# A change to a kernel

A Trainium2 kernel in Tile for eight cores. Each change is traced through the code before it is run; then its result is given, and at the end why.

## The inputs

From the reference program:

~~~python
D_MODEL = 1024
BATCH = 1
SEQ = 256
DEPTH = 2
EPS = 1e-6
D_FF = 4 * D_MODEL
CONV_CH = D_MODEL // 2
CONV_WIDTH = 31
ATTN_HEAD_DIM = 64
ATTN_HEADS = (D_MODEL // 2) // ATTN_HEAD_DIM
ATTN_WIDTH = ATTN_HEADS * ATTN_HEAD_DIM
MOBA_BLOCK = 256
MOBA_TOP_K = 3
MOBA_Q_CHUNK = 32
AB_IN_WIDTH = 2 * CONV_CH + 3 * ATTN_WIDTH
AB_OUT_WIDTH = CONV_CH + ATTN_WIDTH
LRU_WIDTH = D_MODEL
LRU_HEADS = 8
LRU_BLOCK = LRU_WIDTH // LRU_HEADS
LRU_CONV_WIDTH = 4
LRU_C = 8.0
N_EVEN = (DEPTH + 1) // 2
N_ODD = DEPTH // 2
kernel_name = "hybrid_conformer_moba_rglru_block"
_drawn_inputs = setup_float32
def setup_float32(seed: int = 0) -> dict:
    key = jax.random.key(0)
    ks = iter(jax.random.split(key, 32))
    f32 = jnp.float32
    def nrm(shape, fan_in):
        return jax.random.normal(next(ks), shape, f32) * (fan_in ** -0.5)
    def gain(shape):
        return 1.0 + 0.02 * jax.random.normal(next(ks), shape, f32)
    def bias(shape):
        return 0.01 * jax.random.normal(next(ks), shape, f32)
    x = jax.random.normal(next(ks), (BATCH, SEQ, D_MODEL), f32)
    a_c = jax.random.uniform(next(ks), (N_ODD, LRU_WIDTH), f32, 0.9, 0.999)
    a_base = a_c ** (1.0 / LRU_C)
    lam = jnp.log(a_base) - jnp.log1p(-a_base)
    return {
        "x": x,
        "mix_norm": gain((DEPTH, D_MODEL)),
        "mlp_norm": gain((DEPTH, D_MODEL)),
        "w_up": nrm((DEPTH, D_MODEL, D_FF), D_MODEL),
        "w_down": nrm((DEPTH, D_FF, D_MODEL), D_FF),
        "ab_w_in": nrm((N_EVEN, D_MODEL, AB_IN_WIDTH), D_MODEL),
        "ab_conv_w": nrm((N_EVEN, CONV_WIDTH, CONV_CH), CONV_WIDTH),
        "ab_ln_g": gain((N_EVEN, CONV_CH)),
        "ab_ln_b": bias((N_EVEN, CONV_CH)),
        "ab_w_out": nrm((N_EVEN, AB_OUT_WIDTH, D_MODEL), AB_OUT_WIDTH),
        "c_w_in": nrm((N_ODD, D_MODEL, 2 * LRU_WIDTH), D_MODEL),
        "c_conv_w": nrm((N_ODD, LRU_CONV_WIDTH, LRU_WIDTH), LRU_CONV_WIDTH),
        "c_conv_b": bias((N_ODD, LRU_WIDTH)),
        "c_w_r": nrm((N_ODD, LRU_HEADS, LRU_BLOCK, LRU_BLOCK), LRU_BLOCK),
        "c_b_r": bias((N_ODD, LRU_HEADS, LRU_BLOCK)),
        "c_w_i": nrm((N_ODD, LRU_HEADS, LRU_BLOCK, LRU_BLOCK), LRU_BLOCK),
        "c_b_i": bias((N_ODD, LRU_HEADS, LRU_BLOCK)),
        "c_lambda": lam,
        "c_w_out": nrm((N_ODD, LRU_WIDTH, D_MODEL), LRU_WIDTH),
        "final_norm": gain((D_MODEL,)),
    }
def setup_float32(seed=0):
    import zlib
    import numpy as np
    out = dict(_drawn_inputs(seed))
    spreads = {}
    factors = {'mix_norm': 2.85,
     'ab_ln_g': 14.1,
     'ab_ln_b': 27.884,
     'c_conv_b': 23.405,
     'c_b_r': 64.0,
     'c_b_i': 81.824,
     'final_norm': 23.476,
     'mlp_norm': 5.207}
    for name, (base, spread) in spreads.items():
        noise = np.random.default_rng([zlib.crc32(name.encode()), seed]).standard_normal(out[name].shape)
        drawn = base * np.exp(spread * noise) if base else spread * noise
        out[name] = __import__('jax').numpy.asarray(drawn.astype(out[name].dtype))
    for name, factor in factors.items():
        out[name] = (out[name] * factor).astype(out[name].dtype)
    return out
def setup_inputs():
    return {k: jnp.asarray(v).astype(jnp.bfloat16) for k, v in setup_float32(0).items()}
~~~

## The kernel

This version passes the check below. Lines that stand in the diff are not repeated here, as marked.

~~~python
from concourse import mybir
import concourse.bass as bass
from concourse.masks import make_identity
AF = mybir.ActivationFunctionType
OP = mybir.AluOpType
AX = mybir.AxisListType
BF = mybir.dt.bfloat16
F32 = mybir.dt.float32
MESH = ("core_a", "core_b", "hbm")
GROUPS = [list(range(8))]
EPS = 1e-6
LOG_SET = "natural_log_exp_and_others"
def input_shard_spec():
    return {
        "w_up": (None, None, MESH),
        "w_down": (None, MESH, None),
        "ab_conv_w": (None, None, MESH),
        "ab_w_out": (None, None, "hbm"),
        "c_w_out": (None, None, "hbm"),
        "c_conv_w": (None, None, MESH),
        "c_conv_b": (None, MESH),
        "c_w_r": (None, MESH, None, None),
        "c_b_r": (None, MESH, None),
        "c_w_i": (None, MESH, None, None),
        "c_b_i": (None, MESH, None),
        "c_lambda": (None, MESH),
    }
def kernel(tc, ins, outs):
    with tc.sbuf_pool(name="sb", bufs=1) as sb, tc.psum_pool(name="ps", bufs=1) as psp:
        with tc.manual_schedule():
            body(tc, ins, outs, sb, psp)
def body(tc, ins, outs, sb, psp):
# ... lines 33 to 42 stand in the diff
        return psp.tile(shape, dt, name=name, tag="bank%d" % b)
# ... lines 44 to 60 stand in the diff
    xo = st([64, 512], BF, "xo")
    nc.sync.dma_start(out=xo[:], in_=ins["x"][0, bass.ds((pid // 2) * 64, 64), bass.ds(half * 512, 512)])
    wo0 = st([128, 8, 512], BF, "wo0")
    for h in (1, 0):
        for q in range(2):
            nc.sync.dma_start(
                out=wo0[:, 4 * h + 2 * q : 4 * h + 2 * q + 2, :],
                in_=ins["ab_w_out"][0, 512 * h : 512 * h + 512, :].rearrange("(p b) c -> p b c", b=4)[:, 2 * q : 2 * q + 2, :],
            )
    prC = st([8, 128], BF, "prC")
    nc.sync.dma_start(out=prC[0:4, :], in_=ins["c_conv_w"][0])
    for r, nm in ((4, "c_conv_b"), (7, "c_lambda")):
        nc.sync.dma_start(out=prC[r : r + 1, :], in_=ins[nm][:, :])
    for r, nm in ((5, "c_b_r"), (6, "c_b_i")):
        nc.sync.dma_start(out=prC[r : r + 1, :], in_=ins[nm][:, 0, :])
    wup = [st([128, 8, 512], BF, "wup%d" % i) for i in range(2)]
    wdn = [st([128, 4, 1024], BF, "wdn%d" % i) for i in range(2)]
    cwi = st([128, 8, 2, 128], BF, "cwi")
    wri = st([128, 2, 128], BF, "wri")
    wo1 = st([128, 8, 512], BF, "wo1")
    gf = st([128, 256], BF, "gf")
    gate_n = [0]
    def gate(t):
        P.memset(t, 0.0)
    def load_up(i, k0):
        nc.sync.dma_start(out=wup[i][:, k0 : k0 + 2, :], in_=ins["w_up"][i, 128 * k0 : 128 * k0 + 256, :].rearrange("(k p) c -> p k c", p=128))
    def load_dn(i, f):
        nc.sync.dma_start(out=wdn[i][:, f, :], in_=ins["w_down"][i, 128 * f : 128 * f + 128, :])
    def load_cwi():
        csrc = ins["c_w_in"][0].rearrange("(k p) (g c) -> p k g c", p=128, g=2)
        for g in (1, 0):
            for q in range(2):
                nc.sync.dma_start(out=cwi[:, 4 * q : 4 * q + 4, g, :], in_=csrc[:, 4 * q : 4 * q + 4, g, bass.ds(pid * 128, 128)])
        nc.sync.dma_start(out=wri[:, 0, :], in_=ins["c_w_r"][0, 0])
        nc.sync.dma_start(out=wri[:, 1, :], in_=ins["c_w_i"][0, 0])
    def load_wo1():
        for q in range(4):
            nc.sync.dma_start(out=wo1[:, 2 * q : 2 * q + 2, :], in_=ins["c_w_out"][0, 256 * q : 256 * q + 256, :].rearrange("(r p) c -> p r c", p=128))
    def load_gf():
        for q in range(4):
            nc.sync.dma_start(
# ... lines 102 to 109 stand in the diff
    yar = st([128, 4, 64], BF, "yar")
    xg = [st([128, 4, 64], BF, "xg%d" % i) for i in range(2)]
    hx = [[st([128, 8, 2, 64], BF, "hx%d_%d" % (i, p)) for p in range(2)] for i in range(2)]
    dn = [[st([128, 8, 2, 32], BF, "dn%d_%d" % (i, p)) for p in range(4)] for i in range(2)]
    dr = [[st([128, 8, 2, 32], BF, "dr%d_%d" % (i, p)) for p in range(4)] for i in range(2)]
    x2b = st([128, 8, 32], BF, "x2b")
    cx = st([128, 4, 8, 2, 32], BF, "cx")
    r2 = st([128, 32], F32, "r2")
    rb2 = st([128, 8, 32], F32, "rb2")
# ... lines 119 to 126 stand in the diff
        def send(dst, src, pat, kind="rearrange", **kw):
            send_to(dst[:], sem_of[id(dst)], src, pat, kind, **kw)
        def send_to(dst, s, src, pat, kind="rearrange", **kw):
            inc = cc.remote_dma_broadcast_einops(dst, src, remote_sem=s, **{kind: pat}, **kw)
            cc.wait_inc(s, inc, acquire=[dst])
        idb = st([128, 128], BF, "idb")
        make_identity(nc, idb[:])
        onesb = st([128, 128], BF, "onesb")
# ... lines 135 to 215 stand in the diff
            id2[:].unsqueeze(1).broadcast_to([128, 16, 64]),
            prBT[:, 0:16].unsqueeze(2).broadcast_to([128, 16, 64]),
            op=OP.mult,
# ... lines 219 to 227 stand in the diff
        rbx = st([128, 256], F32, "rbx")
        S.copy(rbx[:], prb[:])
        pqk = bank([128, 256], F32, 4, "pqk")
        for k in range(8):
            T.matmul(pqk[:], win[:, k, 2:4, :], xt[:, k, :], start=(k == 0), stop=(k == 7))
        psc = bank([128, 384], F32, 5, "psc")
        gt = st([64, 256], F32, "gt")
        V.tensor_tensor(gt[:], pvg[64:128, :], rbx[64:128, :], op=OP.mult)
        S.activation(gt[:], gt[:], AF.Tanh, scale=0.5)
        vt = st([64, 256], F32, "vt")
# ... lines 238 to 245 stand in the diff
        T.matmul(psc[:, 128:384], idb[:], bias[:, 128:384], start=False, stop=False, skip_group_check=True)
        pv = bank([128, 2, 64], F32, 2, "pv")
        for i in range(2):
            for k in range(8):
                T.matmul(pv[:, i, :], xt[:, k, 128 * i : 128 * i + 128], win[:, k, 4, :], start=(k == 0), stop=(k == 7))
# ... lines 251 to 265 stand in the diff
        pe = st([128, 384], BF, "pe")
        sl = (slice(0, 128), slice(128, 384))
# ... lines 268 to 347 stand in the diff
                k, c, p = ks[n]
                T.matmul(
                    pz[f][:],
                    wup[i][:, k, 128 * f : 128 * f + 128],
                    hx[i][p][:, c::2, k % 2, :],
                    start=(n == 0),
                    stop=(n == 7),
                )
# ... lines 356 to 524 stand in the diff
            V.tensor_copy(
# ... lines 526 to 569 stand in the diff
~~~

## The check

Each version is built for the chip and then run in the instruction-level simulator with its race detector on. The run must end, and the outputs must be finite and agree with the reference within bounds. A version can fail by a data race, a semaphore race, a deadlock, NaN or inf, wrong values, a read of memory that it has not written, or a refusal by the build. The simulator fills memory that was never written with NaN and refuses most reads of bytes that still belong to an earlier tile. Tile gives a tile its slot at its first write; tiles of one tag take their slots in the order in which the code first writes them, while other ready work may be reordered; a deadlock over slots is found when the kernel is built. The race detector takes semaphore waits and drains, with what follows from them, as order. Queue order serves between TensorE's matmuls and transposes, except in the row-tile case below; on another engine it does not order a compute instruction's write after an earlier compute instruction's read, whatever the distance. It also counts as data races, when nothing orders them, two engines on one PSUM bank and 32-partition quadrant, reads included; two matmuls from different row tiles of one tiling mode into one bank and quadrant; and two Pool instructions in which different Q7 cores both read or both write the same 16 partitions, the cores being counted from each operand's start partition. A wait on an engine's compute instruction covers its earlier compute instructions. Most reads of SBUF or PSUM bytes last written under another tensor's name are refused, padding included.

## Change 1, to the kernel above

~~~diff
--- before.py
+++ after.py
@@ -33,10 +33,6 @@
     nc = tc.nc
     V, S, P, T = nc.vector, nc.scalar, nc.gpsimd, nc.tensor
     out = outs[0]
-    pid = nc.sync.partition_id()
-    half = pid % 2
-    pidv = nc.vector.partition_id()
-    halfv = pidv % 2
     def st(shape, dt, name):
         return sb.tile(shape, dt, name=name)
     def bank(shape, dt, b, name):
@@ -44,17 +40,22 @@
     xs = st([128, 2, 1024], BF, "xs")
     nc.sync.dma_start(out=xs[:, 0, :], in_=ins["x"][0, 0:128, :])
     nc.scalar.dma_start(out=xs[:, 1, :], in_=ins["x"][0, 128:256, :])
+    S.preload_act_table_set("exp_and_others")
     prA = st([16, 128], BF, "prA")
-    nc.sync.dma_start(out=prA[:], in_=ins["mix_norm"][:, :].rearrange("a (k p) -> (a k) p", p=128))
+    nc.scalar.dma_start(out=prA[:], in_=ins["mix_norm"][:, :].rearrange("a (k p) -> (a k) p", p=128))
     prB = st([32, 128], BF, "prB")
     V.memset(prB[:], 0.0)
     nc.scalar.dma_start(out=prB[0:15, :], in_=ins["ab_conv_w"][0, 0:30, :].rearrange("(j two) c -> j (two c)", two=2))
     nc.scalar.dma_start(out=prB[15:16, 0:64], in_=ins["ab_conv_w"][0, 30:31, :])
+    pid = nc.sync.partition_id()
+    half = pid % 2
+    pidv = nc.vector.partition_id()
+    halfv = pidv % 2
     win = st([128, 8, 5, 64], BF, "win")
     wsrc = ins["ab_w_in"][0].rearrange("(k p) (g c) -> p k g c", p=128, g=5)
     for g in (1, 0, 2, 3, 4):
         nc.sync.dma_start(out=win[:, :, g, :], in_=wsrc[:, :, g, bass.ds(pid * 64, 64)])
-    nc.scalar.dma_start(out=prB[16:32, :], in_=ins["mlp_norm"][:, :].rearrange("a (k p) -> (a k) p", p=128))
+    nc.sync.dma_start(out=prB[16:32, :], in_=ins["mlp_norm"][:, :].rearrange("a (k p) -> (a k) p", p=128))
     lnp = st([128, 2, 4], BF, "lnp")
     nc.sync.dma_start(out=lnp[:, 0, :], in_=ins["ab_ln_g"][0].rearrange("(p b) -> p b", b=4))
     nc.sync.dma_start(out=lnp[:, 1, :], in_=ins["ab_ln_b"][0].rearrange("(p b) -> p b", b=4))
@@ -102,8 +103,6 @@
                 out=gf[32 * q : 32 * q + 32, :],
                 in_=ins["final_norm"][256 * q : 256 * q + 256].partition_broadcast(32),
             )
-    load_up(0, 0)
-    load_up(0, 2)
     zc = st([64, 4, 2, 64], BF, "zc")
     ya = st([64, 4, 2, 64], BF, "ya")
     zcr = st([128, 4, 64], BF, "zcr")
@@ -119,8 +118,8 @@
     yc = st([128, 4, 2, 64], BF, "yc")
     ycr = st([128, 8, 64], BF, "ycr")
     fo = st([128, 256], BF, "fo")
-    fr = st([128, 8, 256], BF, "fr")
-    shared = [zcr, yar, *hx[0], *hx[1], *dr[0], *dr[1], rb2, ycr, fr, cx]
+    fr = [st([64, 8, 256], BF, "fr%d" % h) for h in range(2)]
+    shared = [zcr, yar, *hx[0], *hx[1], *dr[0], *dr[1], rb2, ycr, *fr, cx]
     with tc.collective(replica_groups=GROUPS, shared_outs=[t[:] for t in shared], sems=len(shared) + 3) as cc:
         sem_of = {id(t): s for t, s in zip(shared, cc.sems)}
         cx_sems = cc.sems[len(shared) - 1 :]
@@ -135,81 +134,84 @@
         V.memset(onesb[:], 1.0)
         wrm = st([128, 512], BF, "wrm")
         V.memset(wrm[:], 0.0)
-        pwm = bank([128, 512], F32, 7, "pwm")
+        nwarm = [0]
         def warm(n, cols=256):
+            nwarm[0] += 1
+            pwm = bank([128, 512], F32, 7, "pwm%d" % nwarm[0])
             for _ in range(n):
                 T.matmul(pwm[:, 0:cols], onesb[:], wrm[:, 0:cols], start=True, stop=True)
-        onesf = st([128, 128], F32, "onesf")
-        V.memset(onesf[:], 1.0)
-        onel = st([128, 128], BF, "onel")
-        V.memset(onel[:], 1.0 / 512)
         epst = st([128, 1], F32, "epst")
         V.memset(epst[:], EPS)
         nhalf = st([128, 2], F32, "nhalf")
         V.memset(nhalf[:], -0.5)
+        quart = st([128, 1], F32, "quart")
+        V.memset(quart[:], 0.25)
         stab = st([128, 8], F32, "stab")
         for h in range(8):
             V.memset(stab[:, h : h + 1], 2.0 ** -(h + 1))
-        z2 = st([128, 288], BF, "z2")
-        V.memset(z2[:], 0.0)
-        xp = st([128, 260], BF, "xp")
-        V.memset(xp[:], 0.0)
         slope = st([128, 1], F32, "slope")
         V.tensor_copy(slope[:], stab[:, bass.ds(pidv, 1)])
-        dist = st([128, 384], F32, "dist")
-        P.iota(dist[:, 0:128], [[1, 128]], base=0, channel_multiplier=-1, allow_small_or_imprecise_dtypes=True)
-        P.iota(dist[:, 128:384], [[1, 256]], base=-128, channel_multiplier=-1, allow_small_or_imprecise_dtypes=True)
-        warm(10)
         idf = st([128, 128], F32, "idf")
         V.tensor_copy(idf[:], idb[:])
         id2 = st([128, 64], F32, "id2")
         V.tensor_scalar(id2[0:64, :], idf[0:64, 0:64], 0.5, None, op0=OP.mult)
         V.tensor_scalar(id2[64:128, :], idf[64:128, 64:128], 0.5, None, op0=OP.mult)
+        dist = st([128, 384], F32, "dist")
+        P.iota(dist[:, 0:128], [[1, 128]], base=0, channel_multiplier=-1, allow_small_or_imprecise_dtypes=True)
+        P.iota(dist[:, 128:384], [[1, 256]], base=-128, channel_multiplier=-1, allow_small_or_imprecise_dtypes=True)
         bias0 = st([128, 384], BF, "bias0")
         V.tensor_scalar(bias0[:], dist[:], slope[:], None, op0=OP.mult)
         bias = st([128, 384], BF, "bias")
         P.affine_select(bias[:, 0:128], bias0[:, 0:128], [[-1, 128]], OP.is_ge, -1e30, base=0, channel_multiplier=1)
         P.affine_select(bias[:, 128:384], bias0[:, 128:384], [[-1, 256]], OP.is_ge, -1e30, base=128, channel_multiplier=1)
-        S.preload_act_table_set("exp_and_others")
+        onesf = st([128, 128], F32, "onesf")
+        P.memset(onesf[:], 1.0)
+        onel = st([128, 128], BF, "onel")
+        P.memset(onel[:], 1.0 / 512)
+        z2 = st([128, 288], BF, "z2")
+        P.memset(z2[:], 0.0)
+        xp = st([128, 260], BF, "xp")
+        P.memset(xp[:], 0.0)
         ssq = st([128, 2], F32, "ssq")
         junk0 = st([128, 1024], BF, "junk0")
         junk1 = st([128, 1024], BF, "junk1")
-        S.activation(junk0[:], xs[:, 0, :], AF.Square, scale=1.0 / 32, accum_out=ssq[:, 0:1])
         V.scalar_tensor_tensor(
             junk1[:], xs[:, 1, :], 1.0 / 1024, xs[:, 1, :], op0=OP.mult, op1=OP.mult, accum_out=ssq[:, 1:2]
         )
-        px = [bank([128, 4, 256], BF, q, "px%d" % q) for q in range(2)]
-        def xpose(q, i):
-            for k in range(4):
-                T.transpose(px[q][:, k, 128 * i : 128 * i + 128], xs[:, i, 128 * (4 * q + k) : 128 * (4 * q + k) + 128], idb[:])
-        xpose(0, 0)
+        S.activation(junk0[:], xs[:, 0, :], AF.Square, scale=1.0 / 32, accum_out=ssq[:, 0:1])
+        pxb = [bank([128, 3, 256], BF, b, "px%d" % b) for b in (0, 1, 5)]
+        def px(k):
+            return pxb[k // 3][:, k % 3, :]
+        warm(5)
         prAT = st([128, 16], F32, "prAT")
         ppa = bank([128, 16], BF, 2, "ppa")
-        T.transpose(ppa[:], prA[:], idb[0:16, 0:16])
+        prBT = st([128, 32], F32, "prBT")
+        ppb = bank([128, 32], BF, 6, "ppb")
+        for i in (1, 0):
+            for k in range(8):
+                T.transpose(px(k)[:, 128 * i : 128 * i + 128], xs[:, i, 128 * k : 128 * k + 128], idb[:])
+            if i == 1:
+                T.transpose(ppa[:], prA[:], idb[0:16, 0:16])
+                warm(1)
         V.tensor_copy(prAT[:], ppa[:])
-        xpose(0, 1)
-        xpose(1, 0)
-        xpose(1, 1)
         def gmix(a, k):
             return prAT[:, 8 * a + k : 8 * a + k + 1]
         xt = st([128, 8, 256], BF, "xt")
+        dve_k = (0, 1, 2, 6, 7)
         for k in range(8):
-            src = px[k // 4][:, k % 4, :]
-            if k in (1, 4, 6):
-                S.activation(xt[:, k, :], src, AF.Copy, scale=gmix(0, k))
+            if k in dve_k:
+                V.tensor_scalar(xt[:, k, :], px(k), gmix(0, k), None, op0=OP.mult)
             else:
-                V.tensor_scalar(xt[:, k, :], src, gmix(0, k), None, op0=OP.mult)
-            if k == 3:
+                S.activation(xt[:, k, :], px(k), AF.Copy, scale=gmix(0, k))
+            if k == 1:
                 V.tensor_scalar(ssq[:], ssq[:], EPS, None, op0=OP.add)
                 rx = st([128, 2], F32, "rx")
                 P.tensor_tensor(rx[:], ssq[:], nhalf[:], op=OP.pow)
+        T.transpose(ppb[:], prB[:], idb[0:32, 0:32])
+        V.tensor_copy(prBT[:], ppb[:])
         dg = st([128, 2, 128], F32, "dg")
         for i in range(2):
             V.tensor_scalar(dg[:, i, :], idf[:], rx[:, i : i + 1], None, op0=OP.mult)
-        prBT = st([128, 32], F32, "prBT")
-        ppb = bank([128, 32], BF, 2, "ppb")
-        T.transpose(ppb[:], prB[:], idb[0:32, 0:32])
-        V.tensor_copy(prBT[:], ppb[:])
         dd = st([128, 16, 64], BF, "dd")
         P.tensor_tensor(
             dd[:],
@@ -219,9 +221,10 @@
         )
         def gmlp(a, k):
             return prBT[:, 16 + 8 * a + k : 16 + 8 * a + k + 1]
+        korder = (0, 3, 1, 4, 2, 5, 6, 7)
         pvg = bank([128, 256], F32, 3, "pvg")
-        for k in range(8):
-            T.matmul(pvg[:], win[:, k, 0:2, :], xt[:, k, :], start=(k == 0), stop=(k == 7))
+        for n, k in enumerate(korder):
+            T.matmul(pvg[:], win[:, k, 0:2, :], xt[:, k, :], start=(n == 0), stop=(n == 7))
         prb = bank([128, 256], F32, 6, "prb")
         for i in range(2):
             T.matmul(prb[:, 128 * i : 128 * i + 128], onesf[:], dg[:, i, :], start=True, stop=True)
@@ -238,8 +241,10 @@
         V.tensor_tensor(vt[:], pvg[0:64, :], rbx[0:64, :], op=OP.mult)
         qT = st([64, 256], BF, "qT")
         kT = st([64, 256], BF, "kT")
-        V.scalar_tensor_tensor(z2[0:64, 30:286], gt[:], 1.0, vt[:], op0=OP.add, op1=OP.mult)
-        V.scalar_tensor_tensor(z2[64:128, 29:285], gt[:], 1.0, vt[:], op0=OP.add, op1=OP.mult)
+        for h in range(2):
+            hs_ = slice(128 * h, 128 * h + 128)
+            V.scalar_tensor_tensor(z2[0:64, 30 + 128 * h : 158 + 128 * h], gt[:, hs_], 1.0, vt[:, hs_], op0=OP.add, op1=OP.mult)
+            V.scalar_tensor_tensor(z2[64:128, 29 + 128 * h : 157 + 128 * h], gt[:, hs_], 1.0, vt[:, hs_], op0=OP.add, op1=OP.mult)
         V.scalar_tensor_tensor(qT[:], pqk[0:64, :], 0.125, rbx[0:64, :], op0=OP.mult, op1=OP.mult)
         V.tensor_tensor(kT[:], pqk[64:128, :], rbx[64:128, :], op=OP.mult)
         T.matmul(psc[:, 0:128], idb[:], bias[:, 0:128], start=True, stop=False, skip_group_check=True)
@@ -251,15 +256,25 @@
         vb = st([128, 2, 64], BF, "vb")
         for i in range(2):
             S.activation(vb[:, i, :], pv[:, i, :], AF.Copy, scale=rx[:, i : i + 1])
-        pcv = bank([64, 256], F32, 6, "pcv")
-        for j in range(16):
-            T.matmul(pcv[:], dd[:, j, :], z2[:, 2 * j : 2 * j + 256], start=(j == 0), stop=(j == 15))
+        S.preload_act_table_set(LOG_SET)
+        pcv = [bank([64, 128], F32, b, "pcv%d" % b) for b in (6, 0)]
+        def dup_half(dst, src, h, eng):
+            d = dst[:, 2 * h : 2 * h + 2, :, :]
+            a = src[:].rearrange("p (s t) -> p s t", s=2).unsqueeze(2).broadcast_to([64, 2, 2, 64])
+            if eng is S:
+                S.copy(d, a)
+            else:
+                V.tensor_copy(d, a)
+        for h in range(2):
+            for j in range(16):
+                T.matmul(pcv[h][:], dd[:, j, :], z2[:, 128 * h + 2 * j : 128 * h + 2 * j + 128], start=(j == 0), stop=(j == 15))
+            dup_half(zc, pcv[h], h, (V, S)[h])
+        T.matmul(psc[:, 128:384], qT[:, 128:256], kT[:], start=False, stop=True, skip_group_check=True)
         T.matmul(psc[:, 0:128], qT[:, 0:128], kT[:, 0:128], start=False, stop=True, skip_group_check=True)
-        T.matmul(psc[:, 128:384], qT[:, 128:256], kT[:], start=False, stop=True, skip_group_check=True)
-        pcvv = pcv[:].rearrange("p (s t) -> p s t", s=4)
-        S.copy(zc[:, :, 0, :], pcvv)
-        V.tensor_copy(zc[:, :, 1, :], pcvv)
         send(zcr, zc[:].rearrange("p s d t -> p (s d) t"), "R (a b) S t -> S (R a) b t", sizes={"b": 4})
+        gate(wup[0][0:1, 0, 0:1])
+        for k0 in (0, 4):
+            load_up(0, k0)
         nmx = st([128, 2], F32, "nmx")
         sm = st([128, 2], F32, "sm")
         rs = st([128, 2], F32, "rs")
@@ -268,80 +283,96 @@
         for i in (1, 0):
             V.tensor_reduce(nmx[:, i : i + 1], psc[:, sl[i]], axis=AX.X, op=OP.max, negate=True)
             S.activation(pe[:, sl[i]], psc[:, sl[i]], AF.Exp, bias=nmx[:, i : i + 1], accum_out=sm[:, i : i + 1])
-        S.preload_act_table_set(LOG_SET)
-        ppt = bank([128, 3, 128], BF, 0, "ppt")
+        warm(6)
+        zsq = st([128, 4, 64], BF, "zsq")
+        V.tensor_tensor(zsq[:], zcr[:], zcr[:], op=OP.mult)
+        pst = bank([128, 2, 64], F32, 2, "pst")
+        pst2 = bank([128, 64], F32, 6, "pst2")
+        for b in range(4):
+            T.matmul(pst[:, 0, :], onel[:], zcr[:, b, :], start=(b == 0), stop=(b == 3))
+        for b in range(4):
+            T.matmul(pst2[:], onel[:], zsq[:, b, :], start=(b == 0), stop=(b == 3))
+        mu = st([128, 64], F32, "mu")
+        var = st([128, 64], F32, "var")
+        lnf = st([128, 2, 4], F32, "lnf")
+        ppt = bank([128, 3, 128], BF, 1, "ppt")
         pt = st([128, 3, 128], BF, "pt")
-        warm(8)
-        for i in (1, 0):
-            V.reciprocal(rs[:, i : i + 1], sm[:, i : i + 1])
+        zd = st([128, 4, 64], F32, "zd")
+        rstd = st([128, 64], F32, "rstd")
+        def bc_b(ap):
+            return ap.unsqueeze(1).broadcast_to([128, 4, 64])
+        def probs(i):
             V.tensor_scalar(pe[:, sl[i]], pe[:, sl[i]], rs[:, i : i + 1], None, op0=OP.mult)
             for j in ((1, 2), (0,))[1 - i]:
                 T.transpose(ppt[:, j, :], pe[:, 128 * j : 128 * j + 128], idb[:])
-        V.tensor_copy(pt[:], ppt[:])
-        po = bank([64, 256], F32, 1, "po")
-        T.matmul(po[:, 0:128], vb[:, 0, :], pt[:, 0, :], start=True, stop=True)
-        T.matmul(po[:, 128:256], vb[:, 0, :], pt[:, 1, :], start=True, stop=False)
-        T.matmul(po[:, 128:256], vb[:, 1, :], pt[:, 2, :], start=False, stop=True)
-        pov = po[:].rearrange("p (s t) -> p s t", s=4)
-        S.copy(ya[:, :, 0, :], pov)
-        V.tensor_copy(ya[:, :, 1, :], pov)
-        send(yar, ya[:].rearrange("p s d t -> p (s d) t"), "R (a b) S t -> S (R a) b t", sizes={"b": 4})
-        gate(wup[0][0:1, 4, 0:1])
-        for k0 in (4, 6):
-            load_up(0, k0)
-        for f in range(2):
-            load_dn(0, f)
-        lnf = st([128, 2, 4], F32, "lnf")
-        V.tensor_copy(lnf[:], lnp[:])
-        zsq = st([128, 4, 64], BF, "zsq")
-        S.activation(zsq[:], zcr[:], AF.Square)
-        pst = bank([128, 2, 64], F32, 2, "pst")
-        for b in range(4):
-            T.matmul(pst[:, 0, :], onel[:], zcr[:, b, :], start=(b == 0), stop=(b == 3))
-        for b in range(4):
-            T.matmul(pst[:, 1, :], onel[:], zsq[:, b, :], start=(b == 0), stop=(b == 3))
-        mu = st([128, 64], F32, "mu")
         V.tensor_copy(mu[:], pst[:, 0, :])
-        def bc_b(ap):
-            return ap.unsqueeze(1).broadcast_to([128, 4, 64])
-        zd = st([128, 4, 64], F32, "zd")
-        var = st([128, 64], F32, "var")
+        V.reciprocal(rs[:, 1:2], sm[:, 1:2])
         V.tensor_tensor(var[:], mu[:], mu[:], op=OP.mult)
-        V.tensor_tensor(var[:], pst[:, 1, :], var[:], op=OP.subtract)
+        probs(1)
+        V.tensor_tensor(var[:], pst2[:], var[:], op=OP.subtract)
+        V.reciprocal(rs[:, 0:1], sm[:, 0:1])
         V.tensor_scalar(var[:], var[:], 0.0, None, op0=OP.max)
-        V.tensor_tensor(zd[:], zcr[:], bc_b(mu[:]), op=OP.subtract)
-        rstd = st([128, 64], F32, "rstd")
+        probs(0)
         S.activation(rstd[:], var[:], AF.Ln, bias=epst[:])
         S.activation(rstd[:], rstd[:], AF.Exp, scale=-0.5)
         S.preload_act_table_set("silu_and_others")
+        V.tensor_copy(lnf[:], lnp[:])
+        V.tensor_copy(pt[:], ppt[:])
+        V.tensor_tensor(zd[:], zcr[:], bc_b(mu[:]), op=OP.subtract)
+        po = [bank([64, 128], F32, b, "po%d" % b) for b in (3, 4)]
+        T.matmul(po[1][:], vb[:, 0, :], pt[:, 1, :], start=True, stop=False)
+        T.matmul(po[1][:], vb[:, 1, :], pt[:, 2, :], start=False, stop=True)
+        T.matmul(po[0][:], vb[:, 0, :], pt[:, 0, :], start=True, stop=True)
         V.tensor_tensor(zd[:], zd[:], lnf[:, 0, :].unsqueeze(2).broadcast_to([128, 4, 64]), op=OP.mult)
+        dup_half(ya, po[1], 1, V)
+        dup_half(ya, po[0], 0, V)
+        send(yar, ya[:].rearrange("p s d t -> p (s d) t"), "R (a b) S t -> S (R a) b t", sizes={"b": 4})
+        gate(wup[0][0:1, 2, 0:1])
+        for k0 in (2, 6):
+            load_up(0, k0)
+        load_dn(0, 0)
         V.tensor_tensor(zd[:], zd[:], bc_b(rstd[:]), op=OP.mult)
         V.tensor_tensor(zd[:], zd[:], lnf[:, 1, :].unsqueeze(2).broadcast_to([128, 4, 64]), op=OP.add)
         ycv = st([128, 4, 64], BF, "ycv")
         S.activation(ycv[:], zd[:], AF.Silu)
-        pxo = bank([128, 4, 64], BF, 0, "pxo")
+        pxo = bank([128, 4, 64], BF, 6, "pxo")
         for k in range(4):
             T.transpose(pxo[:, k, :], xo[:, 128 * k : 128 * k + 128], idb[0:64, 0:64])
         xres = st([128, 4, 64], F32, "xres")
         V.tensor_copy(xres[:], pxo[:])
-        for k in range(4):
-            V.tensor_scalar(wup[0][:, k, :], wup[0][:, k, :], gmlp(0, k), None, op0=OP.mult)
-        def out_proj(i, w, rhs_of, order, res):
-            pw = [bank([128, 2, 64], F32, (3, 4)[p], "pw%d_%d" % (i, p)) for p in range(2)]
-            for p in range(2):
-                for mi in range(2):
-                    m = 2 * p + mi
-                    for n, kt in enumerate(order):
-                        T.matmul(pw[p][:, mi, :], w[:, kt, 128 * m : 128 * m + 128], rhs_of(kt), start=(n == 0), stop=(n == 7))
-                V.tensor_tensor(xg[i][:, 2 * p : 2 * p + 2, :], pw[p][:], res[:, 2 * p : 2 * p + 2, :], op=OP.add)
-                send(hx[i][p], xg[i][:, 2 * p : 2 * p + 2, :], "R p m t -> S p R m t", "repeat")
+        warm(10)
+        def scale_w(w, k, g, eng):
+            if eng is S:
+                S.activation(w, w, AF.Copy, scale=g)
+            else:
+                eng.tensor_scalar(w, w, g, None, op0=OP.mult)
+        def scale_up(i, k, eng):
+            scale_w(wup[i][:, k, :], k, gmlp(i, k), eng)
+        def out_proj(i, w, rhs_of, groups, res, before=None):
+            pw = [bank([128, 2, 64], F32, (0, 5)[p], "pw%d_%d" % (i, p)) for p in range(2)]
+            for gi, grp in enumerate(groups):
+                if gi and before:
+                    before()
+                for p in range(2):
+                    for n, kt in enumerate(grp):
+                        for mi in range(2):
+                            m = 2 * p + mi
+                            first = gi == 0 and n == 0 and mi == 0
+                            last = gi == len(groups) - 1 and n == len(grp) - 1
+                            T.matmul(
+                                pw[p][:, mi, :], w[:, kt, 128 * m : 128 * m + 128], rhs_of(kt),
+                                start=first, stop=last, skip_group_check=True,
+                            )
+                    if gi == len(groups) - 1:
+                        V.tensor_tensor(xg[i][:, 2 * p : 2 * p + 2, :], pw[p][:], res[:, 2 * p : 2 * p + 2, :], op=OP.add)
+                        send(hx[i][p], xg[i][:, 2 * p : 2 * p + 2, :], "R p m t -> S p R m t", "repeat")
         def own_x1(i):
             x1 = st([128, 2, 2, 2, 32], F32, "x1_%d" % i)
             for p in range(2):
                 V.tensor_copy(x1[:, :, p, :, :], hx[i][p][:, bass.ds((pidv // 2) * 2, 2), :, bass.ds(halfv * 32, 32)])
             return x1[:].rearrange("p a b c t -> p (a b c) t")
-        def up(i, mid):
-            pz = [bank([128, 256], F32, (5, 6, 0, 1)[f], "pz%d_%d" % (i, f)) for f in range(4)]
+        def up(i):
+            pz = [bank([128, 256], F32, (1, 3, 4, 6)[f], "pz%d_%d" % (i, f)) for f in range(4)]
             hid = [st([128, 256], BF, "hid%d_%d" % (i, f)) for f in range(4)]
             ks = [(0, 0, 0), (1, 0, 0), (4, 1, 0), (5, 1, 0), (2, 0, 1), (3, 0, 1), (6, 1, 1), (7, 1, 1)]
             def mm(f, n):
@@ -356,169 +387,176 @@
             for n in range(4):
                 for f in range(4):
                     mm(f, n)
-            x1 = mid()
+            x1 = own_x1(i)
+            sq = st([128, 8, 32], BF, "sq1_%d" % i)
+            P.tensor_tensor(sq[:], x1, x1, op=OP.mult)
             for f in range(4):
                 for n in range(4, 8):
                     mm(f, n)
                 rl = st([128, 256], F32, "rl%d_%d" % (i, f))
                 S.activation(rl[:], pz[f][:], AF.Relu)
                 V.scalar_tensor_tensor(hid[f][:], pz[f][:], 0.0, rl[:], op0=OP.max, op1=OP.mult)
-            return hid, x1
-        def sq_of(i, x1):
-            sq = st([128, 8, 32], BF, "sq1_%d" % i)
-            P.tensor_tensor(sq[:], x1, x1, op=OP.mult)
-            return sq
-        def stats(i, sq):
+            return hid, x1, sq
+        def down(i, hid, x1, sq, extra):
             pm = bank([128, 32], F32, 2, "pm%d" % i)
             for k in range(8):
                 T.matmul(pm[:], onesb[:], sq[:, k, :], start=(k == 0), stop=(k == 7))
+            pd = {}
+            def mm(m, f):
+                if f == 0:
+                    pd[m] = bank([128, 256], F32, (0, 5, 7, 1, 3, 4, 6, 0)[m], "pd%d_%d" % (i, m))
+                T.matmul(pd[m][:], wdn[i][:, f, 128 * m : 128 * m + 128], hid[f][:], start=(f == 0), stop=(f == 3))
+            def evac(m):
+                src = pd[m][:].rearrange("p (s t) -> p s t", s=8)
+                dst = dn[i][m // 2][:, :, m % 2, :]
+                if m % 2 == 0:
+                    S.copy(dst, src)
+                else:
+                    V.tensor_copy(dst, src)
+                    send(dr[i][m // 2], dn[i][m // 2][:], "R p S m t -> S p R m t")
+            for f in range(4):
+                for m in range(4):
+                    mm(m, f)
+            vv = st([128, 32], F32, "vv%d" % i)
             rq = st([128, 32], F32, "rq%d" % i)
-            V.tensor_scalar(rq[:], pm[:], 1.0 / 1024, EPS, op0=OP.mult, op1=OP.add)
-            V.reciprocal(rq[:], rq[:])
-            return rq
-        def down(i, hid, sq):
-            rq = None
-            for p in range(4):
-                pd = bank([128, 2, 256], F32, (3, 4, 5, 6)[p], "pd%d_%d" % (i, p))
-                for mi in range(2):
-                    m = 2 * p + mi
-                    for f in range(4):
-                        T.matmul(pd[:, mi, :], wdn[i][:, f, 128 * m : 128 * m + 128], hid[f][:], start=(f == 0), stop=(f == 3))
-                    src = pd[:, mi, :].rearrange("p (s t) -> p s t", s=8)
-                    if mi == 0:
-                        S.copy(dn[i][p][:, :, mi, :], src)
-                    else:
-                        V.tensor_copy(dn[i][p][:, :, mi, :], src)
-                send(dr[i][p], dn[i][p][:], "R p S m t -> S p R m t")
-                if p == 1:
-                    rq = stats(i, sq)
-            return rq
-        def reduce_piece(i, p):
-            psu = bank([128, 2, 32], F32, p, "psu%d_%d" % (i, p))
+            xm = st([128, 8, 32], F32, "xm%d" % i)
+            for m in range(4):
+                evac(m)
+            V.tensor_scalar(vv[:], pm[:], 1.0 / 1024, EPS, op0=OP.mult, op1=OP.add)
+            V.tensor_tensor(xm[:], x1, bc_m(vv[:], 8), op=OP.mult)
+            for m in range(4, 8):
+                for f in range(4):
+                    mm(m, f)
+                evac(m)
+                if m == 5:
+                    V.reciprocal(rq[:], vv[:])
+                extra(m)
+            return rq, xm
+        def reduce_start(i, p, xm):
+            psu = bank([128, 2, 32], F32, (2, 5, 1, 3)[p], "psu%d_%d" % (i, p))
+            T.matmul(psu[:], idf[:], xm[:, 2 * p : 2 * p + 2, :], start=True, stop=False)
+            return psu
+        def reduce_piece(i, p, psu):
             for r in range(8):
-                T.matmul(psu[:], idb[:], dr[i][p][:, r, :, :], start=(r == 0), stop=(r == 7))
-            return psu
+                T.matmul(psu[:], idb[:], dr[i][p][:, r, :, :], start=False, stop=(r == 7))
         def bc_m(ap, n):
             return ap.unsqueeze(1).broadcast_to([128, n, 32])
-        def bc_tok(ap, n):
-            return ap.unsqueeze(2).broadcast_to([128, n, 32])
-        warm(8)
         def rhs0(kt):
             return ycv[:, kt, :] if kt < 4 else yar[:, kt - 4, :]
-        out_proj(0, wo0, rhs0, (4, 5, 6, 7, 0, 1, 2, 3), xres)
-        gate(wdn[0][0:1, 2, 0:1])
-        for f in (2, 3):
+        out_proj(0, wo0, rhs0, ((4, 5, 6, 7), (0, 1, 2, 3)), xres, lambda: warm(6))
+        gate(wdn[0][0:1, 1, 0:1])
+        for f in (1, 2, 3):
             load_dn(0, f)
         load_cwi()
-        for k in range(4, 8):
-            S.activation(wup[0][:, k, :], wup[0][:, k, :], AF.Copy, scale=gmlp(0, k))
+        for k in (0, 4, 2, 6):
+            scale_up(0, k, V)
+        for k in (1, 5, 3, 7):
+            scale_up(0, k, S if k in (1, 3) else V)
         S.preload_act_table_set(LOG_SET)
         prCT = st([128, 8], F32, "prCT")
         ppc = bank([128, 8], BF, 2, "ppc")
         T.transpose(ppc[:], prC[:], idb[0:8, 0:8])
         V.tensor_copy(prCT[:], ppc[:])
-        warm(6)
-        hid, x1 = up(0, lambda: own_x1(0))
-        sq = sq_of(0, x1)
-        rq = down(0, hid, sq)
-        for k in range(8):
-            V.tensor_scalar(cwi[:, k, :, :], cwi[:, k, :, :], gmix(1, k), None, op0=OP.mult)
-        sq2 = st([128, 8, 32], BF, "sq2")
-        tg = st([128, 8, 32], F32, "tg")
-        pxr = bank([128, 256], F32, 4, "pxr")
-        pg = bank([128, 256], F32, 5, "pg")
-        pm2 = bank([128, 32], F32, 6, "pm2")
-        def cmm(p):
-            for k in (2 * p, 2 * p + 1):
-                for g, ps in ((1, pxr), (0, pg)):
-                    T.matmul(ps[:], cwi[:, k, g, :], cx[:, p, :, k % 2, :], start=(k == 0), stop=(k == 7))
-        def smm(p):
-            for k in (2 * p, 2 * p + 1):
-                T.matmul(pm2[:], onesb[:], sq2[:, k, :], start=(k == 0), stop=(k == 7))
-        warm(4)
-        for p in range(4):
-            psu = reduce_piece(0, p)
-            ms = slice(2 * p, 2 * p + 2)
-            V.tensor_tensor(tg[:, ms, :], psu[:], bc_m(rq[:], 2), op=OP.mult)
-            V.tensor_tensor(x2b[:, ms, :], tg[:, ms, :], x1[:, ms, :], op=OP.add)
-            send_to(cx[:, p], cx_sems[p], x2b[:, ms, :], "R p m t -> S p R m t", "repeat")
-            S.activation(sq2[:, ms, :], x2b[:, ms, :], AF.Square, scale=1.0 / 32)
-            if p:
-                smm(p - 1)
-        cmm(0)
-        cmm(1)
-        smm(3)
-        S.activation(r2[:], pm2[:], AF.Ln, bias=epst[:])
-        S.activation(r2[:], r2[:], AF.Exp, scale=-0.5)
-        send(rb2, r2[:], "R p t -> S p R t", "repeat")
-        gate(wo1[0:1, 0, 0:1])
-        load_wo1()
-        for k0 in (0, 2, 4, 6):
-            load_up(1, k0)
-        load_gf()
-        cmm(2)
-        cmm(3)
+        warm(8)
+        hid, x1, sq = up(0)
+        lam = prCT[:, 7:8]
+        ch = st([128, 4], F32, "ch")
+        bh = st([128, 2], F32, "bh")
         dc = st([128, 4, 128], BF, "dc")
+        def extra0(m):
+            for k in (2 * m - 8, 2 * m - 7):
+                scale_w(cwi[:, k, :, :], k, gmix(1, k), (S, V)[k % 2])
+            if m == 6:
+                V.tensor_scalar(ch[:, 0:1], lam, -1.0, 0.0, op0=OP.mult, op1=OP.max)
+                V.scalar_tensor_tensor(ch[:, 1:2], lam, -1.0, lam, op0=OP.mult, op1=OP.min)
+                V.tensor_scalar(bh[:], prCT[:, 5:7], 0.5, None, op0=OP.mult)
+                S.activation(ch[:, 2:3], ch[:, 1:2], AF.Exp)
+                S.activation(ch[:, 2:3], ch[:, 2:3], AF.Ln, bias=1.0)
+            if m == 7:
+                V.tensor_tensor(ch[:, 2:3], ch[:, 2:3], ch[:, 0:1], op=OP.add)
+                V.tensor_scalar(ch[:, 3:4], ch[:, 2:3], -4.0, None, op0=OP.mult)
+        rq, xm = down(0, hid, x1, sq, extra0)
         P.tensor_tensor(
             dc[:],
             idf[:].unsqueeze(1).broadcast_to([128, 4, 128]),
             prCT[:, 0:4].unsqueeze(2).broadcast_to([128, 4, 128]),
             op=OP.mult,
         )
-        lam = prCT[:, 7:8]
-        c1 = st([128, 4], F32, "c1")
-        V.tensor_scalar(c1[:, 0:1], lam, -1.0, 0.0, op0=OP.mult, op1=OP.max)
-        V.scalar_tensor_tensor(c1[:, 1:2], lam, -1.0, lam, op0=OP.mult, op1=OP.min)
-        S.activation(c1[:, 2:3], c1[:, 1:2], AF.Exp)
-        S.activation(c1[:, 2:3], c1[:, 2:3], AF.Ln, bias=1.0)
-        V.tensor_tensor(c1[:, 2:3], c1[:, 2:3], c1[:, 0:1], op=OP.add)
-        V.tensor_scalar(c1[:, 0:1], c1[:, 2:3], -8.0, None, op0=OP.mult)
-        V.tensor_scalar(c1[:, 1:2], c1[:, 2:3], -16.0, None, op0=OP.mult)
+        sq2 = st([128, 8, 32], BF, "sq2")
+        pxr = bank([128, 256], F32, 4, "pxr")
+        pg = bank([128, 256], F32, 6, "pg")
+        pm2 = bank([128, 32], F32, 0, "pm2")
+        def cmm(p):
+            for g, ps in ((1, pxr), (0, pg)):
+                for k in (2 * p, 2 * p + 1):
+                    T.matmul(ps[:], cwi[:, k, g, :], cx[:, p, :, k % 2, :], start=(k == 0), stop=(k == 7))
+        def smm(p):
+            for k in (2 * p, 2 * p + 1):
+                T.matmul(pm2[:], onesb[:], sq2[:, k, :], start=(k == 0), stop=(k == 7))
+        psus = [reduce_start(0, p, xm) for p in range(4)]
+        warm(2)
+        for p in range(4):
+            reduce_piece(0, p, psus[p])
+            if p:
+                smm(p - 1)
+            if p < 3:
+                warm(1)
+            ms = slice(2 * p, 2 * p + 2)
+            V.tensor_tensor(x2b[:, ms, :], psus[p][:], bc_m(rq[:], 2), op=OP.mult)
+            send_to(cx[:, p], cx_sems[p], x2b[:, ms, :], "R p m t -> S p R m t", "repeat")
+            S.activation(sq2[:, ms, :], x2b[:, ms, :], AF.Square, scale=1.0 / 32)
+        cmm(0)
+        smm(3)
+        S.activation(r2[:], pm2[:], AF.Ln, bias=epst[:])
+        S.activation(r2[:], r2[:], AF.Exp, scale=-0.5)
+        S.preload_act_table_set("exp_and_others")
+        send(rb2, r2[:], "R p t -> S p R t", "repeat")
+        gate(wo1[0:1, 0, 0:1])
+        load_wo1()
+        for k0 in (0, 4, 2, 6):
+            load_up(1, k0)
+        load_gf()
+        cmm(1)
+        cmm(2)
+        cmm(3)
+        warm(3)
         rbf = rb2[:].rearrange("p r t -> p (r t)")
         V.tensor_tensor(xp[:, 3:259], pxr[:], rbf, op=OP.mult)
-        pc4 = bank([128, 256], F32, 0, "pc4")
+        pc4 = bank([128, 256], F32, 2, "pc4")
         for j in range(4):
             T.matmul(pc4[:], dc[:, j, :], xp[:, j : j + 256], start=(j == 0), stop=(j == 3))
-        gq = st([128, 256], F32, "gq")
-        V.tensor_tensor(gq[:], pg[:], rbf, op=OP.mult)
+        gh = st([128, 256], F32, "gh")
+        V.scalar_tensor_tensor(gh[:], pg[:], 0.5, rbf, op0=OP.mult, op1=OP.mult)
         xc = st([128, 256], BF, "xc")
         V.tensor_scalar(xc[:], pc4[:], prCT[:, 4:5], None, op0=OP.add)
-        pri = bank([128, 2, 256], F32, 1, "pri")
+        pri = [bank([128, 256], F32, b, "pri%d" % b) for b in (5, 1)]
         for j in range(2):
-            T.matmul(pri[:, j, :], wri[:, j, :], xc[:], start=True, stop=True)
+            T.matmul(pri[j][:], wri[:, j, :], xc[:], start=True, stop=True)
         gs = st([128, 256], F32, "gs")
-        P.tensor_tensor(gs[:], gq[:], gq[:], op=OP.mult)
+        P.tensor_tensor(gs[:], gh[:], gh[:], op=OP.mult)
         C0 = 2.0 * 0.7978845608028654
-        P.tensor_scalar(gs[:], gs[:], C0 * 0.044715, C0, op0=OP.mult, op1=OP.add)
-        P.tensor_tensor(gs[:], gs[:], gq[:], op=OP.mult)
-        P.tensor_scalar(gs[:], gs[:], -40.0, None, op0=OP.max)
-        zri = st([128, 2, 256], F32, "zri")
+        P.tensor_scalar(gs[:], gs[:], C0 * 4 * 0.044715, C0, op0=OP.mult, op1=OP.add)
+        P.tensor_tensor(gs[:], gs[:], gh[:], op=OP.mult)
         sg = st([128, 2, 256], F32, "sg")
         aa = st([128, 256], F32, "aa")
+        a2 = st([128, 256], F32, "a2")
         mt = st([128, 256], F32, "mt")
-        for j in range(2):
-            V.tensor_scalar(zri[:, j, :], pri[:, j, :], prCT[:, 5 + j : 6 + j], -40.0, op0=OP.add, op1=OP.max)
-        S.activation(sg[:, 0, :], zri[:, 0, :], AF.Exp, scale=-1.0)
-        S.activation(sg[:, 0, :], sg[:, 0, :], AF.Ln, bias=1.0)
-        S.activation(sg[:, 1, :], zri[:, 1, :], AF.Exp, scale=-1.0)
-        S.activation(sg[:, 0, :], sg[:, 0, :], AF.Exp, scale=-1.0)
-        S.activation(sg[:, 1, :], sg[:, 1, :], AF.Ln, bias=1.0)
-        S.activation(mt[:], sg[:, 0, :], AF.Exp, scale=c1[:, 1:2])
-        S.activation(sg[:, 1, :], sg[:, 1, :], AF.Exp, scale=-1.0)
-        S.activation(mt[:], mt[:], AF.Ln, scale=-0.99999994, bias=1.0)
-        S.activation(aa[:], sg[:, 0, :], AF.Exp, scale=c1[:, 0:1])
-        S.activation(mt[:], mt[:], AF.Exp, scale=0.5)
-        S.activation(gs[:], gs[:], AF.Exp, scale=-1.0)
-        S.activation(gs[:], gs[:], AF.Ln, bias=1.0)
-        S.activation(gs[:], gs[:], AF.Exp, scale=-1.0)
         ix = st([128, 256], F32, "ix")
-        V.tensor_tensor(ix[:], sg[:, 1, :], xc[:], op=OP.mult)
+        gg = st([128, 256], BF, "gg")
+        hs = st([128, 256], BF, "hs")
+        S.activation(sg[:, 0, :], pri[0][:], AF.Tanh, scale=0.5, bias=bh[:, 0:1])
+        S.activation(aa[:], sg[:, 0, :], AF.Exp, scale=ch[:, 3:4], bias=ch[:, 3:4])
+        S.activation(sg[:, 1, :], pri[1][:], AF.Tanh, scale=0.5, bias=bh[:, 1:2])
+        S.activation(gs[:], gs[:], AF.Tanh)
+        S.preload_act_table_set("sqrt_and_others")
+        V.tensor_tensor(a2[:], aa[:], aa[:], op=OP.mult)
+        V.scalar_tensor_tensor(ix[:], sg[:, 1, :], 1.0, xc[:], op0=OP.add, op1=OP.mult)
+        S.activation(mt[:], a2[:], AF.Sqrt, scale=-0.25, bias=quart[:])
+        V.scalar_tensor_tensor(gg[:], gs[:], 1.0, gh[:], op0=OP.add, op1=OP.mult)
         V.tensor_tensor(ix[:], ix[:], mt[:], op=OP.mult)
-        hs = st([128, 256], F32, "hs")
         V.tensor_tensor_scan(hs[:], aa[:], ix[:], 0.0, op0=OP.mult, op1=OP.add)
-        P.tensor_tensor(gq[:], gq[:], gs[:], op=OP.mult)
         dup = lambda t: t[:].rearrange("p (s t) -> p s t", s=4).unsqueeze(2).broadcast_to([128, 4, 2, 64])
-        V.tensor_tensor(yc[:], dup(hs), dup(gq), op=OP.mult)
+        V.tensor_tensor(yc[:], dup(hs), dup(gg), op=OP.mult)
         send(ycr, yc[:].rearrange("p s d t -> p (s d) t"), "R p S t -> S p R t")
         res1 = st([128, 4, 64], F32, "res1")
         for a in range(2):
@@ -526,44 +564,51 @@
                 res1[:, 2 * a : 2 * a + 2, :].rearrange("p m (r t) -> p m r t", r=2),
                 cx[:, bass.ds(halfv * 2 + a, 1), bass.ds((pidv // 2) * 2, 2), :, :].rearrange("p o r m t -> p (o m) r t"),
             )
-        for k in range(8):
-            if k % 2:
-                S.activation(wup[1][:, k, :], wup[1][:, k, :], AF.Copy, scale=gmlp(1, k))
-            else:
-                V.tensor_scalar(wup[1][:, k, :], wup[1][:, k, :], gmlp(1, k), None, op0=OP.mult)
-        warm(10)
-        out_proj(1, wo1, lambda kt: ycr[:, kt, :], range(8), res1)
+        for k in (0, 4, 2, 6):
+            scale_up(1, k, V)
+        for k in (1, 5, 3, 7):
+            scale_up(1, k, S)
+        warm(24)
+        out_proj(1, wo1, lambda kt: ycr[:, kt, :], (range(8),), res1)
         gate(wdn[1][0:1, 0, 0:1])
         for f in range(4):
             load_dn(1, f)
-        warm(6)
-        hid, x3 = up(1, lambda: own_x1(1))
-        sq3 = sq_of(1, x3)
-        rq = down(1, hid, sq3)
+        warm(8)
+        hid, x3, sq3 = up(1)
+        rq, xm = down(1, hid, x3, sq3, lambda m: None)
         pft = bank([128, 256], BF, 4, "pft")
-        pms = bank([128, 1], F32, 5, "pms")
+        pms = bank([128, 1], F32, 6, "pms")
         sq4 = st([128, 8, 4, 32], BF, "sq4")
         x4 = st([128, 8, 32], BF, "x4")
-        warm(4)
-        for p in range(4):
-            psu = reduce_piece(1, p)
-            ms = slice(2 * p, 2 * p + 2)
-            V.tensor_tensor(tg[:, ms, :], psu[:], bc_m(rq[:], 2), op=OP.mult)
-            V.tensor_tensor(x4[:, ms, :], tg[:, ms, :], x3[:, ms, :], op=OP.add)
-            S.activation(sq4[:, ms, :, :], x4[:, ms, :].unsqueeze(2).broadcast_to([128, 2, 4, 32]), AF.Square, scale=1.0 / 32)
+        def fin_t(p):
             for mi in range(2):
-                m = 2 * p + mi
-                T.transpose(pft[32 * p : 32 * p + 32, 128 * mi : 128 * mi + 128], x4[:, m, :], idb[:])
+                T.transpose(pft[32 * p : 32 * p + 32, 128 * mi : 128 * mi + 128], x4[:, 2 * p + mi, :], idb[:])
+        def fin_s(p):
             for m in (2 * p, 2 * p + 1):
                 T.matmul(pms[:], sq4[:, m, :, :], onesb[:, 0:1], start=(m == 0), stop=(m == 7))
+        psus = [reduce_start(1, p, xm) for p in range(4)]
+        warm(2)
+        for p in range(4):
+            reduce_piece(1, p, psus[p])
+            if p:
+                fin_t(p - 1)
+                fin_s(p - 1)
+            ms = slice(2 * p, 2 * p + 2)
+            V.tensor_tensor(x4[:, ms, :], psus[p][:], bc_m(rq[:], 2), op=OP.mult)
+            S.activation(sq4[:, ms, :, :], x4[:, ms, :].unsqueeze(2).broadcast_to([128, 2, 4, 32]), AF.Square, scale=1.0 / 32)
+        fin_t(3)
+        fin_s(3)
         rf = st([128, 1], F32, "rf")
-        S.activation(rf[:], pms[:], AF.Ln, bias=epst[:])
-        S.activation(rf[:], rf[:], AF.Exp, scale=-0.5)
+        S.activation(rf[:], pms[:], AF.Sqrt, bias=epst[:])
+        V.reciprocal(rf[:], rf[:])
         V.scalar_tensor_tensor(fo[:], pft[:], rf[:], gf[:], op0=OP.mult, op1=OP.mult)
-        send(fr, fo[:], "R p c -> S p R c", "repeat")
-        for q in range(4):
-            eng = (nc.sync, nc.scalar)[q % 2]
-            eng.dma_start(
-                out=out[0, :, 256 * q : 256 * q + 256].rearrange("(r t) c -> t r c", t=32),
-                in_=fr[32 * q : 32 * q + 32, :, :],
-            )
+        for h in range(2):
+            send(fr[h], fo[64 * h : 64 * h + 64, :], "R p c -> S p R c", "repeat")
+        for h in range(2):
+            for q in range(2):
+                eng = (nc.sync, nc.scalar)[q]
+                c0 = 512 * h + 256 * q
+                eng.dma_start(
+                    out=out[0, :, c0 : c0 + 256].rearrange("(r t) c -> t r c", t=32),
+                    in_=fr[h][32 * q : 32 * q + 32, :, :],
+                )
~~~

### Trace

1. The diff, hunk by hunk.
 - `pid`/`pidv` move below the prB loads. prA goes to the scalar queue, `prB[16:32]` to sync, and the first table preload moves up.
 - The early `load_up(0, 0)` and `load_up(0, 2)` go.
 - `fr` becomes two [64, 8, 256] tiles, each in `shared`.
 - `warm` allocates a fresh `pwm` in bank 7 per call. Four memsets move to Pool.
 - `px` becomes three [128, 3, 256] tiles in banks 0, 1, 5; ppb moves to bank 6; `korder` is added.
 - z2 writes, `pcv` (banks 6, 0), softmax, LayerNorm (pst 2, pst2 6, ppt 1) and `po` (3, 4) are split.
 - out_proj (banks 0, 5), up (1, 3, 4, 6), down (0, 5, 7, 1, 3, 4, 6, 0) and reduce (2, 5, 1, 3) are rewritten.
 - The gates use Tanh and Sqrt, `hs` is BF, and the tail is split in two.

2. Names. `pid` is first used in the `win` loop, below its new place, and `pidv` at `slope`. `down` calls `bc_m`, defined below it but before `down(0, ...)` runs. `gmix`, `gmlp`, `idf` and `quart` all precede use. No unbound name appears.

3. Semaphores. `shared` holds 2 + 4 + 8 + rb2 + ycr + 2 fr + cx = 19 entries, and `sems=len(shared) + 3` gives 22. `cx_sems = cc.sems[len(shared) - 1 :]` is entries 18 to 21, four for p = 0..3. Each fr half has its own entry through `id(t)`. No semaphore is shared by two sends.

4. Input transposes. `px(k)` is tile k//3, row k%3: k=0 bank 0 row 0, k=4 bank 1 row 1, k=7 bank 5 row 1. A tile is 1536 bytes, under 2 KiB. Vector reads k = 0, 1, 2, 6, 7 (banks 0, 5) and Scalar reads 3, 4, 5 (bank 1), so the two never share a bank here. prA's transpose into bank 2 is written inside the i=1 pass and copied after the loop. ppb in bank 6 is copied to prBT before prb's matmuls take that bank.

5. Could a bank's next tile be first written while the older one still has a reader later in code, which could be a deadlock? By tag:
 - Bank 0: px0, pcv1, pw0, pd0, pd7, pm2, then layer 1. pd0 is read by `evac(0)` before m=7; pm2 by the Ln before pw1_0.
 - Bank 1: px1, ppt, pz0, pd3, psu2, pri1.
 - Bank 2: ppa, pv, pst, ppc, pm0, psu0, pc4, pm1. pm0 is read into `vv` inside `down`, before `reduce_start`.
 - Bank 3: pvg, po0, pz1, pd4, psu3.
 - Bank 4: pqk, po1, pz2, pd5, pxr, later pft.
 - Bank 5: px5, psc, pw1, pd1, psu1, pri0.
 - Bank 6: ppb, prb, pcv0, pst2, pxo, pz3, pd6, pg, later pms.
 - Bank 7: pwm tiles, pd2. `evac(2)` precedes the next `warm(2)`.
In every list the last reader stands above the next writer, and no tensor instruction needs a vector result that waits on a later tensor instruction.

6. Convolution halves. z2 upper rows take 30:158 and 158:286; lower rows 29:157 and 157:285, the old spans. At h=1, j=15 the read is 158:286, inside 288. `dup_half` builds [64, 2, 2, 64] on both sides and writes zc rows 0:2 by Vector and 2:4 by Scalar from banks 6 and 0. All of zc is written before the send.

7. Does out_proj lose a partial sum, with `start` only at `gi == 0 and n == 0 and mi == 0`? The Trainium skill's PSUM page says a first matmul clears the bits of the whole bank in the 32-partition quadrants it writes, and one without the flag overwrites where they are clear. For p=0: mi=0 starts and clears the bank, mi=1 lands on clear bits in columns 64:128 and overwrites, and later kt add. p=1 is in bank 5 with its own start. The `warm(6)` between groups touches bank 7 only. Both sums are complete.

8. Loads. wup[0] receives k0 = 0, 4, then 2, 6, so all eight k. wdn[0] receives 0, then 1, 2, 3. Each gate element lies inside the following load, and the tile order covers that overwrite. `scale_up` covers k = 0..7 once per layer, and `extra0` covers cwi k = 0,1 at m=4 up to 6,7 at m=7.

9. down and reduce. `vv` is the mean square plus EPS, `xm = x1 * vv`, `rq = 1/vv`. The psu starts with idf·xm in fp32, adds eight bf16 terms, and is multiplied by rq: x1 + sum·rq, the old value. The four psu groups sit in four different banks, so no start clears another. xm rows 0:2 to 6:8 are all written before `reduce_start`.

10. Is x2 squared before it exists? `smm(p - 1)` reads sq2 rows written in trip p-1; `smm(3)` follows the loop. pm2 starts at k=0 and stops at k=7. On every core the cx sends precede the waits of later steps, so no core waits on a peer that waits on it.

11. Gate arithmetic. r = 0.5(1+tanh(0.5z+0.5b)); `ch[:, 3:4]` = -4·softplus, so exp(ch·t+ch) is exp(-8·softplus·r). `mt` = sqrt(0.25-0.25a²) is half the root, and (t+1)·xc is twice the gated input; the product matches. Could Sqrt see a negative number? t ≥ -1 makes the exponent at most 0, so a ≤ 1 and the argument at least 0. For gelu, gh = q/2 and gs = gh(C0+4·0.044715·C0·gh²) is half the old argument, so (tanh+1)·gh is q·sigmoid. The dropped -40 clamp guarded an exponential that is gone.

12. Table sets. Tanh and Exp run under `exp_and_others`, Ln and Exp under LOG_SET, and the final Sqrt under `sqrt_and_others`, with only Copy, Relu and Square between. `hs` in BF holds scan output; its later reader rounds to BF anyway. Whether the builder objects to a bf16 scan output the Trainium skill does not say.

13. Pool. The new memsets start at partition 0, as do the gates and tensor ops, so each Q7 core keeps its own 16 partitions. No new Pool operand is in PSUM.

14. Tail. fr[h] partition 32q+t holds fo partition 64h+32q+t, and `c0 = 512 * h + 256 * q` is the old column of piece 2h+q. Rows 64:128 of fo land on partitions 0:63 of fr[1]; zcr's pattern likewise remaps partitions. SBUF growth is a few KiB, mainly fr.

15. Forecast. The riskiest new access is the mi=1 matmul of pw without a start flag; the mi=0 line just before it, with `start=first`, clears its bits. Bank reuse closes in every list. What remains is small: the bf16 scan output and the 64-partition shared tiles. A pass is expected.

Verdict before the run: it passes the check (chance of passing: 82 in 100).

### Result

The version passed the check.

## Why change 1 passed

A near version deadlocked:

~~~text
concourse.bass_interp.DeadlockException: Deadlock detected!
Tile pd0_2_630 (needed by I-631, InstMatmult from kernel.py::406) is waiting for a slot of tag 'bank7' of pool 'ps' (bufs=1); all of that tag's slots are held by pwm_194.
If the tiles on a line above must be live at the same time, raise bufs= for their tag or give some of them another tag.
Core 0, ins I-633, InstMatmult from kernel.py::406 deadlocked waiting for instruction I-631, InstMatmult from kernel.py::406 to start in instruction I-633
Core 0, ins I-634, InstMatmult from kernel.py::406 deadlocked waiting for instruction I-633, InstMatmult from kernel.py::406 to start in instruction I-634
[cut]
~~~

From that version to this one:

~~~diff
--- before.py
+++ after.py
@@ -135,6 +135,8 @@
         wrm = st([128, 512], BF, "wrm")
         V.memset(wrm[:], 0.0)
-        pwm = bank([128, 512], F32, 7, "pwm")
+        nwarm = [0]
         def warm(n, cols=256):
+            nwarm[0] += 1
+            pwm = bank([128, 512], F32, 7, "pwm%d" % nwarm[0])
             for _ in range(n):
                 T.matmul(pwm[:, 0:cols], onesb[:], wrm[:, 0:cols], start=True, stop=True)
~~~

The easiest place to break is bank 7. `down` now takes `(0, 5, 7, 1, 3, 4, 6, 0)[m]`, so `pd[2]` sits in bank 7, which the kernel before the change gave to `pwm` alone. The tag has one slot (`bufs=1`).

In the near version all `warm` calls write one `pwm` tile. Calls after `down(0, ...)`, such as the `warm(2)` following `psus = [reduce_start(0, p, xm) ...]`, still use it, so it cannot be released before `pd[2]` is first written. Under `tc.manual_schedule()` TensorE keeps its code order, so the TensorE instructions that follow wait behind the first write of `pd[2]`. The message says so: `pd0_2_630`, needed by I-631, waits for 'bank7', "held by pwm_194", and I-633 and I-634 wait behind it.

The rule comes from the message and the stated slot behaviour: a tile holds its slot until its last use.

The line that keeps it right is `pwm = bank([128, 512], F32, 7, "pwm%d" % nwarm[0])` inside `warm`. Each call gets its own tile, finished when its matmuls end, so `warm(8)` before `up(0)` is over before `pd[2]`. The reverse hand-over is also in order: `evac(2)` stands inside `down`, above the next `warm`. Nothing reads `pwm`, so no other engine holds it.

The single tile was harmless in the earlier kernel because its `pd` tiles used banks 3 to 6.

On a chip. No chip run of this version is shown, and a pass in the simulator leaves that open.

The trace in hindsight. The forecast was right. Step 5 decided it: it lists "pwm tiles, pd2" in bank 7 and notes that `evac(2)` precedes the next `warm(2)`, on step 1's fact that `warm` allocates a fresh tile per call. It did not spell out that a single `pwm` would hold the slot past `pd[2]`. Step 15 put the greatest risk at the `mi=1` matmul; the near run puts it at bank 7. One clause is inexact: step 12 says that only Copy, Relu and Square come between, but the `AF.Silu` that writes `ycv` also runs, under its own `S.preload_act_table_set("silu_and_others")`. The forecast does not turn on it. 

The pass settles step 12's doubt whether the build takes a bf16 scan output, and step 15's about the 64-partition shared tiles, for build and simulator only. Step 14's space remark gave no sum; the build accepted the size.

To carry over. When a change puts a new tile into a one-slot PSUM tag that a long-lived scratch tile already uses, check whether any use of that scratch tile comes after the new tile's first write. If one does, and both are on one engine that `tc.manual_schedule()` keeps in code order, the slot is never free in time; allocating a fresh tile for each use, as here, or giving one of them another tag avoids it.
